# A change to a kernel

A Trainium2 kernel in Tile for eight cores. Each change is traced through the code before it is run; then its result is given, and at the end why.

## The inputs

From the reference program:

~~~python
D_MODEL = 1024
BATCH = 1
SEQ = 256
DEPTH = 2
CHUNK = 64
Q_BLOCK = 128
SPARSE_Q_BLOCK = 64
TOKEN_BLOCK = 128
D_MIX = D_MODEL
DIFF_WIDTH = D_MIX // 2
DSA_WIDTH = D_MIX - DIFF_WIDTH
DIFF_HEAD_DIM = 64
DIFF_V_DIM = 2 * DIFF_HEAD_DIM
DIFF_HEADS = DIFF_WIDTH // DIFF_V_DIM
DSA_HEAD_DIM = 64
DSA_HEADS = DSA_WIDTH // DSA_HEAD_DIM
IDX_HEADS = 4
IDX_DIM = 64
IDX_TOPK_MAX = 256
DIFF_QK_COLS = DIFF_HEADS * 2 * DIFF_HEAD_DIM
DIFF_V_COLS = DIFF_HEADS * DIFF_V_DIM
DSA_COLS = DSA_HEADS * DSA_HEAD_DIM
IDX_Q_COLS = IDX_HEADS * IDX_DIM
IN_WIDTHS = (DIFF_QK_COLS, DIFF_QK_COLS, DIFF_V_COLS, DSA_COLS, DSA_COLS, DSA_COLS, IDX_Q_COLS, IDX_DIM, IDX_HEADS)
V_SEGMENTS = (2, 5)
IN_COLS = sum(IN_WIDTHS)
PEER_HEADS = 8
PEER_N_KEYS = 128
PEER_N_EXPERTS = PEER_N_KEYS * PEER_N_KEYS
PEER_QUERY_DIM = 256
PEER_HALF_DIM = PEER_QUERY_DIM // 2
PEER_TOPK = 16
PLE_DIM = 256
LN_EPS = 1e-5
DEEPNORM_ALPHA = (2 * DEPTH) ** 0.25
DEEPNORM_BETA = (8 * DEPTH) ** -0.25
~~~

The reference program's inputs, by name, type and shape, before any split over the cores:

~~~text
x: bfloat16 [1, 256, 1024]
p: bfloat16 [2, 1, 256, 256]
ln_in_g: bfloat16 [1024]
ln_in_b: bfloat16 [1024]
w_in: bfloat16 [2, 1024, 3396]
w_out: bfloat16 [2, 1024, 1024]
diff_lambda: bfloat16 [2, 4, 64]
diff_subln_g: bfloat16 [2, 128]
ln1_g: bfloat16 [2, 1024]
ln1_b: bfloat16 [2, 1024]
peer_wq: bfloat16 [2, 1024, 2048]
peer_subkeys: bfloat16 [2, 8, 2, 128, 128]
peer_u: bfloat16 [2, 16384, 1024]
peer_v: bfloat16 [2, 16384, 1024]
ple_wg: bfloat16 [2, 1024, 1024]
ple_bg: bfloat16 [2, 1024]
ple_wp: bfloat16 [2, 256, 1024]
ln2_g: bfloat16 [2, 1024]
ln2_b: bfloat16 [2, 1024]
~~~

## The kernel

This version passes the check below. Parts that the changes do not touch are left out, as marked.

~~~python
import math
from concourse import mybir
import concourse.bass as bass
from concourse.masks import make_identity
BF = mybir.dt.bfloat16
F32 = mybir.dt.float32
U32 = mybir.dt.uint32
ALU = mybir.AluOpType
ACT = mybir.ActivationFunctionType
AX = mybir.AxisListType
RG = [list(range(8))]
ALL8 = ("core_a", "core_b", "hbm")
# ... lines 13 to 24 left out
        "x": (None, ALL8, None),
        "p": (None, None, ALL8, None),
        "peer_wq": (None, None, ALL8),
        "peer_subkeys": (None, ALL8, None, None, None),
        "peer_u": (None, ALL8, None),
        "peer_v": (None, ALL8, None),
    }
def kernel(tc, ins, outs):
# ... lines 33 to 39 stand in the diff
        with tc.manual_schedule(engines={E.PE, E.DVE, E.Activation, E.SP, E.Pool}):
            _body(tc, nc, ins, outs[0], pid, cp, wp, sp, ap, psA, psT, psB)
def _body(tc, nc, ins, out, pid, cp, wp, sp, ap, psA, psT, psB):
    grp = pid // 2
    half = pid % 2
    V, S, P, T = nc.vector, nc.scalar, nc.gpsimd, nc.tensor
    SYNC = mybir.DependencyInfo(mybir.DependencyClass.Sync, mybir.DependencyReason.DATA)
    def after(load, inst):
        tc.add_manual_dep(load.ins, inst.ins.name, SYNC, reason="paced load")
    xs = ap.tile([32, 1024], BF, name="xs", tag="ln_st")
    nc.sync.dma_start(out=xs[:], in_=ins["x"][0])
    S.preload_act_table_set("natural_log_exp_and_others")
    vrow0 = cp.tile([16, 128], BF, name="vrow0")
    for i, nm in enumerate(("ln_in_g", "ln_in_b")):
        S.dma_start(out=vrow0[i * 8:i * 8 + 8, :], in_=ins[nm].rearrange("(k p) -> k p", p=128))
    voff = {nm: i * 16 for i, nm in enumerate(("ln1_g", "ln1_b", "ln2_g", "ln2_b"))}
    voff["sub"] = 64
    queue = []
    W = {}
    def bulk(tile, dst, src, paced):
        d = nc.sync.dma_start(out=dst, in_=src)
        if paced is not None:
            after(d, paced)
    def feed(n, paced=None):
        for _ in range(n):
            if queue:
                queue.pop(0)(paced)
    def lazy(key, mk):
        if key not in W:
            W[key] = mk()
        return W[key]
    def q_w(l):
        src = ins["w_in"][l]
        def mk():
            return wp.tile([128, 8, 1092], BF, name="w_in_sb", tag="w")
        def idx(paced):
            t = lazy(("w", l), mk)
            bulk(t, t[:, :, 768:1092], src[:, 3072:3396].rearrange("(k p) c -> p k c", p=128), paced)
        queue.append(idx)
        for s in (0, 1, 3, 4, 2, 5):
            def seg(paced, s=s):
                t = lazy(("w", l), mk)
                bulk(t, t[:, :, s * 128:(s + 1) * 128],
                     src[:, bass.ds(grp * 128 + s * 512, 128)].rearrange("(k p) c -> p k c", p=128), paced)
            queue.append(seg)
    def q_mat(key, name, l, tag):
        src = ins[name][l].rearrange("(k p) c -> p k c", p=128)
        for k in range(8):
            def one(paced, k=k):
                t = lazy((key, l), lambda: wp.tile([128, 8, 1024], BF, name=key + "_sb", tag=tag))
                bulk(t, t[:, k, :], src[:, k, :], paced)
            queue.append(one)
    def q_wq(l):
        src = ins["peer_wq"][l].rearrange("(k p) c -> p k c", p=128)
        for k in range(2):
            def one(paced, k=k):
                t = lazy(("wq", l), lambda: wp.tile([128, 8, 256], BF, name="wq_sb"))
                bulk(t, t[:, k * 4:k * 4 + 4, :], src[:, k * 4:k * 4 + 4, :], paced)
            queue.append(one)
    def q_wp(l):
        src = ins["ple_wp"][l].rearrange("(k p) c -> p k c", p=128)
        def one(paced):
            t = lazy(("wp", l), lambda: wp.tile([128, 2, 1024], BF, name="wp_sb"))
            bulk(t, t[:], src, paced)
        queue.append(one)
    def q_v(l):
        src = ins["peer_v"][l].rearrange("(i j) d -> j i d", j=128)
        for i in range(16):
            def one(paced, i=i):
                t = lazy(("v", l), lambda: wp.tile([128, 16, 1024], BF, name="v_sb", tag="v"))
                bulk(t, t[:, i, :], src[:, i, :], paced)
            queue.append(one)
    uraw = {0: [], 1: []}
    def q_u(l, i0, i1):
        src = ins["peer_u"][l].rearrange("(i j) d -> j i d", j=128)
        for i in range(i0, i1):
            def one(paced, i=i):
                t = sp.tile([128, 1024], BF, name="u_raw")
                uraw[l].append(t)
                bulk(t, t[:], src[:, i, :], paced)
            queue.append(one)
    q_w(0)
    feed(1)
# ... lines 123 to 130 stand in the diff
    P.memset(tbias[:], -0.5 * FBASE / FRES)
    tab = cp.tile([128, 8, 4], F32, name="tab")
    for c in range(8):
        P.memset(tab[:, c, 0:1], float(128 * (c % 2)))
        P.memset(tab[:, c, 1:2], -(2.0 ** (-2 * (c // 2) - 2)))
        P.memset(tab[:, c, 2:3], float(c * 32))
        P.memset(tab[:, c, 3:4], float(c % 2))
# ... lines 138 to 144 stand in the diff
    mx = cp.tile([128, 8, 2, 32], BF, name="mx")
    P.memset(mx[:], 0.0)
    self_f = cp.tile([128, 2, 32], F32, name="self_f")
    P.iota(self_f[:], pattern=[[128, 2], [-1, 32]], base=0, channel_multiplier=1, allow_small_or_imprecise_dtypes=True)
    iotar = cp.tile([128, 128, 8], BF, name="iotar")
# ... lines 150 to 171 stand in the diff
    S.dma_start(out=vrow[64:66, :], in_=ins["diff_subln_g"][:, :])
    lamv = ap.tile([128, 512], BF, name="lamv", tag="gsd1")
    S.dma_start(out=lamv[:], in_=ins["diff_lambda"].rearrange("l a d -> (l a d)").unsqueeze(0).to_broadcast([128, 512]))
    skr = cp.tile([128, 4, 128], BF, name="skr")
    late_dma = []
    late_dma.append(S.dma_start(out=skr[:], in_=ins["peer_subkeys"].rearrange("l h c k d -> k (l h c) d")))
    prow = cp.tile([32, 2, 256], BF, name="prow")
# ... lines 179 to 194 stand in the diff
            n = cc.remote_dma_broadcast_einops(dst, src, remote_sem=recv, repeat=pat)
            cc.wait_inc(recv, n, acquire=[dst])
    def alltoall(dst, src, pat):
        with tc.collective(replica_groups=RG, shared_outs=[dst], sems=1) as cc:
            (recv,) = cc.sems
            n = cc.remote_dma_broadcast_einops(dst, src, remote_sem=recv, rearrange=pat)
            cc.wait_inc(recv, n, acquire=[dst])
    def send(cc, i, dst, src, buf):
        n = cc.remote_dma_broadcast_einops(dst, src, remote_sem=cc.sems[i], rearrange="R p S f -> S p R f")
        cc.wait_inc(cc.sems[i], n, acquire=[buf])
    def gather_h(hb, nm, tag):
        t = ap.tile([128, 8, 8, 32], BF, name=nm, tag=tag)
        allgather(t[:].rearrange("p r k t -> p r (k t)"), hb[:].rearrange("p k t -> p (k t)"), "R p f -> S p R f")
        return t
    for d in late_dma:
        after(d, hb_i)
    hT = gather_h(hb, "hT", "R1")
    q_u(0, 0, 5)
    q_mat("wo", "w_out", 0, "wo")
    q_u(0, 5, 11)
    q_wq(0)
    q_u(0, 11, 16)
    for i in (1, 2, 5):
        queue.insert(i, queue.pop({1: 5, 2: 6, 5: 7}[i]))
    feed(10, hb_i)
    V.tensor_copy(core[:], tab[:, bass.ds(pid, 1), :])
    c128h, cslope, ct0, chalf = (core[:, 0, i:i + 1] for i in range(4))
    def mk_wik(l):
        w = W[("w", l)]
        wik = ap.tile([128, 8, 128], BF, name="wik")
        W[("wik", l)] = wik
        V.tensor_copy(wik[:, :, 0:64], w[:, :, 1024:1088])
        V.tensor_copy(wik[:, :, 64:128], w[:, :, 1024:1088])
    mk_wik(0)
    ce = cp.tile([128, 1], F32, name="ce")
    V.memset(ce[0:64, :], 64.0)
    V.memset(ce[64:128, :], 128.0)
# ... lines 232 to 251 stand in the diff
    skT = cp.tile([128, 4, 128], BF, name="skT")
# ... lines 253 to 266 stand in the diff
        P.tensor_scalar(sel[:], self_f[:], ct0, None, op0=ALU.is_equal)
    late_pool()
    lscr = ap.tile([128, 64], F32, name="lscr", tag="osq")
    small = []
    def late_b():
        for l in range(2):
            for a in range(2):
                S.activation(lscr[:], lpr[:, l, a, :], ACT.Identity, accum_out=lsum[:, l, a:a + 1])
        S.activation(lexp[:], lsum[:], ACT.Exp)
        vps = psT.tile([128, 66], BF, name="tp")
        T.transpose(vps[:], vrow[:], ident[0:66, 0:66])
        small.append(lambda: V.tensor_copy(vec[:], vps[:]))
        for l in range(2):
            small.append(lambda l=l: V.tensor_sub(nlam[:, l:l + 1], lexp[:, l, 1:2], lexp[:, l, 0:1]))
            gs = vec[:, voff["sub"] + l:voff["sub"] + l + 1]
            small.append(lambda l=l, gs=gs: V.tensor_scalar(gsub[:, l:l + 1], gs, 1.0 - lam_init[l], None, op0=ALU.mult))
            small.append(lambda l=l: V.tensor_scalar_add(nlam[:, l:l + 1], nlam[:, l:l + 1], -lam_init[l]))
    def late_c():
        skp = psT.tile([128, 4, 128], BF, name="tp")
        for i in range(4):
            T.transpose(skp[:, i, :], skr[:, i, :], ident[:])
        S.copy(skT[:], skp[:])
        ptp = psT.tile([128, 4, 32], BF, name="tp")
        for l in range(2):
            for k in range(2):
                T.transpose(ptp[:, l * 2 + k, :], prow[:, l, k * 128:(k + 1) * 128], ident[0:32, 0:32])
        S.copy(pT[:], ptp[:])
# ... lines 294 to 331 stand in the diff
            for _ in range(n):
                T.matmul(ps[:], lhsT=ident[:], rhs=iotar[:, 0:64, :].rearrange("p a b -> p (a b)"), start=True, stop=True)
    UT = {}
    ucount = {0: 0, 1: 0}
    def units(l, n, eng):
        for _ in range(n):
            i = ucount[l]
            if i >= 16:
                return
            if l not in UT:
                UT[l] = wp.tile([128, 16, 8, 128], BF, name="UT", tag="UT")
            while not uraw[l]:
                feed(1)
            ucount[l] += 1
            u = uraw[l].pop(0)
            tp = psT.tile([128, 8, 128], BF, name="tp")
            for k in range(8):
                T.transpose(tp[:, k, :], u[:, k * 128:(k + 1) * 128], ident[:])
            if eng == "S":
                S.copy(UT[l][:, i], tp[:])
            else:
                V.tensor_copy(UT[l][:, i], tp[:])
    warm(6)
    for l in range(2):
        w = W[("w", l)]
        wik = W[("wik", l)]
        hq = ap.tile([128, 8, 128], BF, name="hq")
        V.tensor_copy(hq[:].rearrange("p k (r t) -> p r k t", r=4), hT[:, bass.ds(half * 4, 4)])
        hN = ap.tile([128, 8, 256], BF, name="hN", tag="R2")
        V.tensor_copy(hN[:].rearrange("p k (r t) -> p r k t", r=8), hT[:])
        def projT(c0, n, q, wt=None):
            ps = psA.tile([128, n], F32, name="mm")
            for k in range(8):
                lw = w[:, k, c0:c0 + 128] if wt is None else wt[:, k, :]
                T.matmul(ps[:], lhsT=lw, rhs=hq[:, k, :] if q else hT[:, :, k, :], start=(k == 0), stop=(k == 7))
# ... lines 367 to 369 left out
        S.copy(ikT[:], ikp[:])
        for a in range(2):
            ps = projT(768 + a * 128, 128, True)
            V.tensor_copy(qz[0:64, a * 2, :], ps[0:64, :])
            if a == 0:
                S.copy(qz[64:128, a * 2 + 1, :], ps[64:128, :])
            else:
                V.tensor_copy(qz[64:128, a * 2 + 1, :], ps[64:128, :])
        iwp = psA.tile([128, 4], F32, name="mm")
        for k in range(8):
            T.matmul(iwp[:], lhsT=hq[:, k, :], rhs=w[:, k, 1088:1092], start=(k == 0), stop=(k == 7))
        iw = ap.tile([128, 4], F32, name="iw")
        feed(4, V.tensor_copy(iw[:], iwp[:]))
        acc = ap.tile([128, 256], F32, name="iacc", tag="iacc")
        rls = []
        for a in range(2):
            dp = psB.tile([128, 2, 256], F32, name="pb")
            for b in range(2):
                T.matmul(dp[:, b, :], lhsT=qz[:, a * 2 + b, :], rhs=ikT[:], start=True, stop=True)
# ... lines 389 to 393 left out
        for a in range(2):
            for b in range(2):
                V.scalar_tensor_tensor(acc[:], rls[a][:, b, :], iw[:, a * 2 + b:a * 2 + b + 1], prev[:], op0=ALU.mult, op1=ALU.add)
# ... lines 397 to 406 left out
        ps = projT(0, 128, True)
        S.mul(qz[0:64, 4, :], ps[0:64, :], 0.125)
        S.mul(qz[64:128, 5, :], ps[64:128, :], 0.125)
        ps = projT(128, 256, False)
        dkT = ap.tile([128, 256], BF, name="dkT")
        S.copy(dkT[:], ps[:])
        if l == 0:
            late_b()
        units(l, 1, "S")
        dsp = psB.tile([128, 2, 256], F32, name="pb")
        for m in range(2):
            T.matmul(dsp[:, m, :], lhsT=qz[:, 4 + m, :], rhs=dkT[:], start=True, stop=False)
            T.matmul(dsp[:, m, :], lhsT=ident[:], rhs=biasd[:], start=False, stop=True)
        topk_max(0)
        topk_rep(0)
        feed(4, topk_max(1))
# ... lines 423 to 427 left out
        units(l, 1, "S")
        ps = projT(384, 128, True)
        S.mul(qz[0:64, 6, :], ps[0:64, :], 0.125)
        S.mul(qz[64:128, 7, :], ps[64:128, :], 0.125)
        ps = projT(512, 256, False)
        skTt = ap.tile([128, 256], BF, name="skTt")
        S.copy(skTt[:], ps[:])
        dpe = ap.tile([128, 2, 256], BF, name="dpe")
        dsm = ap.tile([128, 2], F32, name="dsm")
        for m in range(2):
            S.activation(dpe[:, m, :], dsp[:, m, :], ACT.Exp, bias=dmx[:, m:m + 1], accum_out=dsm[:, m:m + 1])
        units(l, 1, "S")
        vv = ap.tile([128, 2, 256], BF, name="vv")
        for tk in range(2):
            ps = psA.tile([128, 2, 128], F32, name="mm")
            for c, c0 in ((0, 256), (1, 640)):
                for k in range(8):
                    T.matmul(ps[:, c, :], lhsT=hN[:, k, tk * 128:(tk + 1) * 128], rhs=w[:, k, c0:c0 + 128], start=(k == 0), stop=(k == 7))
            S.copy(vv[:, tk, :], ps[:].rearrange("p a b -> p (a b)"))
# ... lines 447 to 454 left out
        S.mul(dp0[:], dpe[:, 0, :], drc[:, 0:1])
        feed(3, topk_max(4))
        topk_rep(4)
        dp1 = ap.tile([128, 256], BF, name="dp1")
        S.mul(dp1[:], dpe[:, 1, :], dc1[:, 0:1])
        topk_max(5)
        topk_rep(5)
        feed(2, topk_max(6))
# ... lines 463 to 466 left out
        for m in range(2):
            ssp = psB.tile([128, 256], F32, name="pb")
            T.matmul(ssp[:], lhsT=qz[:, 6 + m, :], rhs=skTt[:], start=True, stop=False)
            T.matmul(ssp[:], lhsT=ident[:], rhs=(biass if m == 0 else biasd)[:], start=False, stop=False)
            ssps.append(ssp)
        warm(2)
        tp = psA.tile([128, 2, 128], F32, name="mm")
        for k in range(2):
            for j, dpx in enumerate((dp0, dp1)):
                T.matmul(tp[:, k, :], lhsT=dpx[:, k * 128:(k + 1) * 128], rhs=ident[:], start=(j == 0), stop=(j == 1))
        wdT = ap.tile([128, 2, 128], BF, name="dfwT")
        S.copy(wdT[:], tp[:])
        ops = psA.tile([128, 128], F32, name="mm")
        for k in range(2):
            T.matmul(ops[:], lhsT=wdT[:, k, :], rhs=vv[:, k, 0:128], start=(k == 0), stop=(k == 1))
        osq = ap.tile([128, 128], F32, name="osq", tag="osq")
        oss = ap.tile([128, 1], F32, name="oss")
        S.activation(osq[:], ops[:], ACT.Square, accum_out=oss[:])
        olg = ap.tile([128, 1], F32, name="olg")
        S.activation(olg[:], oss[:], ACT.Ln, scale=1.0 / 128.0, bias=epst[:])
        orr = ap.tile([128, 1], F32, name="orr")
        S.activation(orr[:], olg[:], ACT.Exp, scale=-0.5)
        on = ap.tile([128, 128], BF, name="on")
        S.mul(on[:], ops[:], orr[:, 0:1])
        selm = ap.tile([128, 256], BF, name="selm")
        selm_i = V.tensor_scalar(selm[:], acc[:], -2e38, NEG, op0=ALU.is_gt, op1=ALU.mult)
        feed(1, selm_i)
        smx = ap.tile([128, 2], F32, name="smx")
        ssm = ap.tile([128, 2], F32, name="ssm")
        src_ = ap.tile([128, 2], F32, name="src_")
        spe = ap.tile([128, 2, 256], BF, name="spe")
        spn = ap.tile([128, 2, 256], BF, name="spn")
        spT = ap.tile([128, 4, 128], BF, name="spT")
        for m in range(2):
            T.matmul(ssps[m][:], lhsT=ident[:], rhs=selm[:], start=False, stop=True)
        osp = psA.tile([128, 128], F32, name="mm")
# ... lines 503 to 513 stand in the diff
        for m in range(2):
            tp = psA.tile([128, 2, 128], BF, name="mm")
            for k in range(2):
                T.transpose(tp[:, k, :], spn[:, m, k * 128:(k + 1) * 128], ident[:])
            V.tensor_copy(spT[:, m * 2:m * 2 + 2, :], tp[:])
        for m in range(2):
            for k in range(2):
                T.matmul(osp[m * 64:(m + 1) * 64, :], lhsT=vv[:, k, 128 + m * 64:128 + (m + 1) * 64], rhs=spT[:, m * 2 + k, :], start=(k == 0), stop=(k == 1))
        mx_i = V.tensor_copy(mx[:, bass.ds(half * 4, 4), 1, :], osp[:].rearrange("p (s t) -> p s t", s=4))
        mr = ap.tile([128, 4, 2, 64], BF, name="mr")
        alltoall(mr[:].rearrange("p g h f -> p (g h) f"), mx[:].rearrange("p s a t -> p s (a t)"), "R p S f -> S p R f")
# ... lines 525 to 531 stand in the diff
        xb = ap.tile([128, 8, 32], BF, name="ln_xb")
        sq = ap.tile([128, 8, 32], BF, name="ln_sq")
        x32 = ap.tile([128, 8, 32], F32, name="ln_x32", tag="ln_st")
        wps = []
        for h in range(2):
            ps = psB.tile([128, 4, 32], F32, name="pb")
            for dt in range(4):
                for k in range(8):
# ... lines 540 to 547 stand in the diff
            S.activation(sq[:, hs], xb[:, hs], ACT.Square)
        for h in range(2):
# ... lines 550 to 570 stand in the diff
        swf = sw[:].bitcast(F32)
        tv = ap.tile([128, 2, 2, 16], F32, name="ptv")
        sw2 = ap.tile([128, 2, 2, 128], F32, name="psw2", tag="psw2")
        def q_mm(ps, c, ks):
            for k in ks:
                T.matmul(ps[:], lhsT=wq[:, k, c * 128:(c + 1) * 128], rhs=h1T[:, :, k, :], start=(k == 0), stop=(k == 7))
        def s_mm(c):
            ps = psA.tile([128, 2, 128], F32, name="mm")
            for tt in range(2):
                T.matmul(ps[:, tt, :], lhsT=qT[:, c, tt * 128:(tt + 1) * 128], rhs=skT[:, l * 2 + c, :], start=True, stop=True)
            return ps
        def s_top(c, ps):
            V.scalar_tensor_tensor(sw[:, c], ps[:].bitcast(I32), -128,
                                   ioki[:].unsqueeze(1).to_broadcast([128, 2, 128]), op0=ALU.bitwise_and, op1=ALU.bitwise_or)
# ... lines 585 to 590 left out
        qp0 = psA.tile([128, 256], F32, name="mm")
        q_mm(qp0, 0, range(8))
        qt_i = V.tensor_copy(qT[:, 0, :], qp0[:])
        feed(4, qt_i)
        qp1 = psA.tile([128, 256], F32, name="mm")
        q_mm(qp1, 1, range(4))
        sp0 = s_mm(0)
# ... lines 598 to 604 stand in the diff
            assert ucount[l] > i2 * 2 + b
            if b == 0:
                fps_[i2] = psB.tile([128, 2, 256], F32, name="pb")
            ps = fps_[i2]
            for k in range(8):
                T.matmul(ps[:, b, :], lhsT=UT[l][:, i2 * 2 + b, k, :], rhs=h1T[:, :, k, :], start=(k == 0), stop=(k == 7))
            if b == 1:
                S.activation(gel[:, i2 * 2:i2 * 2 + 2, :], ps[:], ACT.Gelu)
            if i2 < 6:
                units(l, 1, "S")
        def first_half(i2s):
# ... lines 616 to 622 stand in the diff
        jj = ap.tile([128, 2, 16], I32, name="pjj")
        tii = V.tensor_scalar(ii[:], tvi[:, 0], 127, 7, op0=ALU.bitwise_and, op1=ALU.logical_shift_left)
        feed(4, tii)
        V.tensor_scalar(jj[:], tvi[:, 1], 127, None, op0=ALU.bitwise_and)
        tvv = tv[:].rearrange("p c t k -> p (c t) k")
        dv = ap.tile([128, 4, 16], F32, name="pdv")
        V.tensor_sub(dv[:], tvv, tvv[:, :, 0:1].to_broadcast([128, 4, 16]))
        dq = ap.tile([128, 2, 2, 16], F32, name="pdq")
        V.tensor_scalar(dq[:].rearrange("p c t k -> p (c t) k"), dv[:], FMIN, FRES, op0=ALU.max, op1=ALU.mult)
# ... lines 632 to 634 left out
        for a0, na, nb in BLOCKS:
            for eng, dst, x0, x1 in ((V, cf, dq[:, 0], dq[:, 1]), (P, cpay, ii[:], jj[:])):
                eng.tensor_tensor(dst[:, :, o:o + na * nb].rearrange("p t (a b) -> p t a b", a=na),
                                x0[:, :, a0:a0 + na].unsqueeze(3).to_broadcast([128, 2, na, nb]),
                                x1[:, :, 0:nb].unsqueeze(2).to_broadcast([128, 2, na, nb]), ALU.add)
# ... lines 640 to 657 left out
        S.activation(gth[:], dec[:, 2], ACT.Tanh, scale=0.5 / FRES, bias=tbias[:])
# ... lines 659 to 662 left out
        first_half(range(2, 4))
        gd = ap.tile([128, 2, 16], F32, name="gd")
        V.tensor_scalar(gd[:], gth[:], -1.0, 1.0, op0=ALU.mult, op1=ALU.add)
# ... lines 666 to 668 left out
        gs = ap.tile([128, 2], F32, name="gs")
        for tt in range(2):
            V.tensor_scalar(ge[:, tt, :], gdr[:, tt, :], 2.0, -16.0, op0=ALU.mult, op1=ALU.add, accum_out=gs[:, tt:tt + 1])
        gr = ap.tile([128, 2], F32, name="gr")
        V.reciprocal(gr[:], gs[:])
        pk_i = V.scalar_tensor_tensor(pk[:, :, 2, :], ge[:], -1.0, gr[:].unsqueeze(2).to_broadcast([128, 2, 16]), op0=ALU.add, op1=ALU.mult)
        pka = ap.tile([128, 8, 2, 3, 16], BF, name="pka")
# ... lines 676 to 681 stand in the diff
        for c in range(3):
            for tt in range(2):
                T.matmul(rp[:, c, :], lhsT=pkb[:, tt * 3 + c].rearrange("p r k -> p (r k)"), rhs=sel[:, tt, :], start=(tt == 0), stop=(tt == 1))
# ... lines 685 to 734 stand in the diff
        r32 = ap.tile([128, 8, 32], F32, name="r32")
        vsb = W[("v", l)]
        if l == 0:
            q_w(1)
            q_u(1, 0, 5)
            queue.insert(3, queue.pop(7))
            queue.insert(4, queue.pop(8))
        def resid(hh):
            ps = psA.tile([128, 8, 16], F32, name="mm")
            for r in range(8):
                T.matmul(ps[:].rearrange("p k t -> p (k t)"), lhsT=ident[:], rhs=pr[:, hh, r].rearrange("p k t -> p (k t)"), start=(r == 0), stop=(r == 7))
# ... lines 746 to 761 stand in the diff
        resid(0)
        if l == 0:
            mk_wik(1)
        gps = []
        for h in range(2):
            ps = psB.tile([128, 4, 32], F32, name="pb")
            T.matmul(ps[:].rearrange("p k t -> p (k t)"), lhsT=bgr[:, l, :], rhs=dlt[:, h * 4:h * 4 + 4, :].rearrange("p k t -> p (k t)"), start=True, stop=False)
            gps.append(ps)
        warm(3)
        rb_i = resid(1)
        warm(2)
        feed(9, rb_i)
        wg = W[("wg", l)]
        for h in range(2):
            ps = gps[h]
            for d4 in range(4):
                dt = h * 4 + d4
                for k in range(8):
                    T.matmul(ps[:, d4, :], lhsT=wg[:, k, dt * 128:(dt + 1) * 128], rhs=rb[:, k, :], start=False, stop=(d4 == 3 and k == 7))
        gt = ap.tile([128, 8, 32], F32, name="gt", tag="ln_xg")
        gm = ap.tile([128, 8, 32], F32, name="gm", tag="ln_xn")
        xb = ap.tile([128, 8, 32], BF, name="ln_xb")
        sq = ap.tile([128, 8, 32], BF, name="ln_sq")
        x32 = ap.tile([128, 8, 32], F32, name="ln_x32", tag="ln_st")
        hs = [slice(0, 4), slice(4, 8)]
        for h in range(2):
            S.activation(gt[:, hs[h]], gps[h][:], ACT.Tanh, scale=0.5)
        S.preload_act_table_set("natural_log_exp_and_others")
        for h in range(2):
            V.scalar_tensor_tensor(gm[:, hs[h]], gt[:, hs[h]], 1.0, pph[:, hs[h]], op0=ALU.add, op1=ALU.mult)
        for h in range(2):
            V.tensor_add(xb[:, hs[h]], gm[:, hs[h]], r32[:, hs[h]])
# ... lines 794 to 820 stand in the diff
            cc.wait_inc(cc.sems[h], n, acquire=[fas[h][:]])
    for h in range(2):
        nc.sync.dma_start(out=out[0].rearrange("(r t) (h d) -> h t r d", r=8, h=2)[h], in_=fas[h][:])
~~~

## The check

Each version is built for the chip and then run in the instruction-level simulator with its race detector on. The run must end, and the outputs must be finite and agree with the reference within bounds. A version can fail by a data race, a semaphore race, a deadlock, NaN or inf, wrong values, a read of memory that it has not written, or a refusal by the build. The simulator fills memory that was never written with NaN and refuses most reads of bytes that still belong to an earlier tile. Tile gives a tile its slot at its first write; tiles of one tag take their slots in the order in which the code first writes them, while other ready work may be reordered; a deadlock over slots is found when the kernel is built.

## Change 1, to the kernel above

~~~diff
--- before.py
+++ after.py
@@ -33,7 +33,7 @@
     nc = tc.nc
     E = mybir.EngineType
     with tc.sbuf_pool(name="const", bufs=1) as cp, tc.sbuf_pool(name="wts", bufs=1) as wp, \
-            tc.sbuf_pool(name="stage", bufs=5) as sp, tc.sbuf_pool(name="act", bufs=1) as ap, \
+            tc.sbuf_pool(name="stage", bufs=6) as sp, tc.sbuf_pool(name="act", bufs=1) as ap, \
             tc.psum_pool(name="psA", bufs=4) as psA, tc.psum_pool(name="psT", bufs=2) as psT, \
             tc.psum_pool(name="psB", bufs=2) as psB:
         pid = nc.partition_id()
@@ -123,8 +123,8 @@
     feed(1)
     ident = cp.tile([128, 128], BF, name="ident")
     make_identity(nc, ident[:])
-    identf = cp.tile([32, 32], F32, name="identf")
-    make_identity(nc, identf[:])
+    onesb = cp.tile([128, 128], BF, name="onesb")
+    P.memset(onesb[:], 1.0 / 1024.0)
     epst = cp.tile([128, 1], F32, name="epst")
     P.memset(epst[:], EPS)
     tbias = cp.tile([128, 1], F32, name="tbias")
@@ -138,7 +138,7 @@
     core = cp.tile([128, 1, 4], F32, name="core")
     ios = ap.tile([128, 256], F32, name="ios", tag="iacc")
     P.iota(ios[:], pattern=[[1, 256]], base=0, channel_multiplier=0, allow_small_or_imprecise_dtypes=True)
-    iop = ap.tile([128, 256], F32, name="iop", tag="ln_xc")
+    iop = ap.tile([128, 256], F32, name="iop", tag="grv0")
     P.iota(iop[:], pattern=[[1, 256]], base=0, channel_multiplier=-1, allow_small_or_imprecise_dtypes=True)
     qz = cp.tile([128, 8, 128], BF, name="qz")
     P.memset(qz[:], 0.0)
@@ -150,22 +150,51 @@
     P.iota(iotar[:], pattern=[[-1, 128], [0, 8]], base=127, channel_multiplier=0, allow_small_or_imprecise_dtypes=True)
     ioki = cp.tile([128, 128], I32, name="ioki")
     P.iota(ioki[:], pattern=[[-1, 128]], base=127, channel_multiplier=0)
-    bst = cp.tile([32, 2, 6], F32, name="bst")
-    for k in range(2):
-        V.bn_stats(bst[:, k, :], xs[:, k * 512:(k + 1) * 512])
-    mv = cp.tile([32, 2], F32, name="mv")
-    V.bn_aggr(mv[:], bst[:])
-    rl0 = cp.tile([32, 1], F32, name="rl0")
-    S.activation(rl0[:], mv[:, 1:2], ACT.Ln, bias=epst[0:32, :])
-    rs0 = cp.tile([32, 1], F32, name="rs0")
-    S.activation(rs0[:], rl0[:], ACT.Exp, scale=-0.5)
+    vec = cp.tile([128, 66], F32, name="vec")
+    vec0 = cp.tile([128, 16], F32, name="vec0")
+    def ln_T(xb, sq, x32, gcol, bcol, last=False, vec=None):
+        ps = psA.tile([128, 2, 32], F32, name="mm")
+        for a, src in ((0, xb), (1, sq)):
+            for k in range(8):
+                T.matmul(ps[:, a, :], lhsT=onesb[:], rhs=src[:, k, :], start=(k == 0), stop=(k == 7))
+        m2 = ap.tile([128, 32], F32, name="ln_nm2")
+        S.activation(m2[:], ps[:, 0, :], ACT.Square)
+        var = ap.tile([128, 32], F32, name="ln_var")
+        V.tensor_sub(var[:], ps[:, 1, :], m2[:])
+        mean = ap.tile([128, 32], F32, name="ln_mean")
+        V.tensor_copy(mean[:], ps[:, 0, :])
+        lg = ap.tile([128, 32], F32, name="ln_lg")
+        S.activation(lg[:], var[:], ACT.Ln, bias=epst[:])
+        rstd = ap.tile([128, 32], F32, name="ln_rstd")
+        S.activation(rstd[:], lg[:], ACT.Exp, scale=-0.5)
+        xc = ap.tile([128, 8, 32], F32, name="ln_xc", tag="ln_xc")
+        xg = ap.tile([128, 8, 32], F32, name="ln_xg", tag="ln_xg")
+        for eng, a, b in ((V, 0, 6), (P, 6, 8)):
+            eng.tensor_sub(xc[:, a:b], x32[:, a:b], mean[:].unsqueeze(1).to_broadcast([128, b - a, 32]))
+            eng.tensor_mul(xg[:, a:b], xc[:, a:b], vec[:, gcol + a:gcol + b].unsqueeze(2).to_broadcast([128, b - a, 32]))
+        xn = ap.tile([128, 8, 32], F32, name="ln_xn", tag="ln_xn")
+        hb = ap.tile([128, 8, 32], BF, name="ln_hb")
+        for h in range(2):
+            hs = slice(h * 4, h * 4 + 4)
+            V.tensor_mul(xn[:, hs], xg[:, hs], rstd[:].unsqueeze(1).to_broadcast([128, 4, 32]))
+        for h in range(2):
+            hs = slice(h * 4, h * 4 + 4)
+            hb_i = V.tensor_add(hb[:, hs], xn[:, hs], vec[:, bcol + h * 4:bcol + h * 4 + 4].unsqueeze(2).to_broadcast([128, 4, 32]))
+        h32 = ap.tile([128, 8, 32], F32, name="ln_h32")
+        if not last:
+            V.tensor_add(h32[:], xn[:], vec[:, bcol:bcol + 8].unsqueeze(2).to_broadcast([128, 8, 32]))
+        return hb, h32, hb_i
+    xtp = psT.tile([128, 8, 32], BF, name="tp")
+    for k in range(8):
+        T.transpose(xtp[:, k, :], xs[:, k * 128:(k + 1) * 128], ident[0:32, 0:32])
+    xb0 = ap.tile([128, 8, 32], BF, name="ln_xb")
+    sq0 = ap.tile([128, 8, 32], BF, name="ln_sq")
+    V.tensor_copy(xb0[:], xtp[:])
+    S.activation(sq0[:], xb0[:], ACT.Square)
     vps = psT.tile([128, 16], BF, name="tp")
     T.transpose(vps[:], vrow0[:], ident[0:16, 0:16])
-    vec0 = cp.tile([128, 16], F32, name="vec0")
     V.tensor_copy(vec0[:], vps[:])
-    xn0 = ap.tile([32, 1024], F32, name="xn0", tag="R2")
-    for k in range(2):
-        V.tensor_scalar(xn0[:, k * 512:(k + 1) * 512], xs[:, k * 512:(k + 1) * 512], mv[:, 0:1], rs0[:, 0:1], op0=ALU.subtract, op1=ALU.mult)
+    hb, h32, hb_i = ln_T(xb0, sq0, xb0, 0, 8, vec=vec0)
     vrow = cp.tile([66, 128], BF, name="vrow")
     for nm in ("ln1_g", "ln1_b", "ln2_g", "ln2_b"):
         S.dma_start(out=vrow[voff[nm]:voff[nm] + 16, :], in_=ins[nm].rearrange("l (k p) -> (l k) p", p=128))
@@ -179,16 +208,6 @@
     late_dma.append(S.dma_start(out=prow[:], in_=ins["p"].rearrange("l b t d -> t (l b) d")))
     bgr = cp.tile([8, 2, 128], BF, name="bgr")
     late_dma.append(S.dma_start(out=bgr[:], in_=ins["ple_bg"].rearrange("l (k p) -> k l p", p=128)))
-    xg0 = ap.tile([128, 8, 32], F32, name="ln_xg", tag="ln_xg")
-    hb = ap.tile([128, 8, 32], BF, name="ln_hb")
-    h32 = ap.tile([128, 8, 32], F32, name="ln_h32")
-    for h in range(2):
-        xtp = psA.tile([128, 4, 32], F32, name="mm")
-        for k in range(4):
-            T.transpose(xtp[:, k, :], xn0[:, (h * 4 + k) * 128:(h * 4 + k + 1) * 128], identf[:])
-        V.tensor_mul(xg0[:, h * 4:h * 4 + 4], xtp[:], vec0[:, h * 4:h * 4 + 4].unsqueeze(2).to_broadcast([128, 4, 32]))
-    for h in range(2):
-        hb_i = V.tensor_add(hb[:, h * 4:h * 4 + 4], xg0[:, h * 4:h * 4 + 4], vec0[:, 8 + h * 4:8 + h * 4 + 4].unsqueeze(2).to_broadcast([128, 4, 32]))
     def allgather(dst, src, pat):
         with tc.collective(replica_groups=RG, shared_outs=[dst], sems=1) as cc:
             (recv,) = cc.sems
@@ -232,20 +251,17 @@
     V.tensor_add(ce[:], ce[:], c128h)
     vmask = cp.tile([128, 256], F32, name="vmask")
     V.tensor_scalar(vmask[:], ios[:], ce[:, 0:1], NEG, op0=ALU.is_ge, op1=ALU.mult)
-    dist = ap.tile([128, 256], F32, name="dist", tag="ln_xn")
+    dist = ap.tile([128, 256], F32, name="dist", tag="grv1")
     dist2 = ap.tile([128, 256], F32, name="dist2", tag="iacc")
     biasd = cp.tile([128, 256], BF, name="biasd")
     biass = cp.tile([128, 256], BF, name="biass")
     cslope2 = cp.tile([128, 1], F32, name="cslope2")
-    onesb = cp.tile([128, 128], BF, name="onesb")
-    P.memset(onesb[:], 1.0 / 1024.0)
     dlt = cp.tile([8, 8, 32], BF, name="dlt")
     P.tensor_copy(dlt[:], ident[0:8, 0:8].unsqueeze(2).to_broadcast([8, 8, 32]))
     V.tensor_scalar(dist[:], iop[:], c128h, None, op0=ALU.subtract)
     V.scalar_tensor_tensor(dist[:], dist[:], -1.0, dist[:], op0=ALU.mult, op1=ALU.max)
     V.scalar_tensor_tensor(biasd[:], dist[:], cslope, vmask[:], op0=ALU.mult, op1=ALU.add)
     lam_init = [0.8 - 0.6 * math.exp(-0.3 * i) for i in range(2)]
-    vec = cp.tile([128, 66], F32, name="vec")
     sel = cp.tile([128, 2, 32], BF, name="sel")
     nlam = cp.tile([128, 2], F32, name="nlam")
     gsub = cp.tile([128, 2], F32, name="gsub")
@@ -253,14 +269,11 @@
     pT = cp.tile([128, 4, 32], BF, name="pT")
     lsum = cp.tile([128, 2, 2], F32, name="lsum")
     lexp = cp.tile([128, 2, 2], F32, name="lexp")
-    def bc_t(col):
-        return vec[:, col:col + 8].unsqueeze(2).to_broadcast([128, 8, 32])
     lpr = ap.tile([128, 2, 2, 64], F32, name="lpr", tag="gsd0")
     def late_pool():
         P.tensor_scalar(cslope2[:], cslope, 2.0, None, op0=ALU.mult)
         P.tensor_scalar(dist2[:], dist[:], cslope2[:, 0:1], None, op0=ALU.mult)
         P.tensor_add(biass[:], dist2[:], vmask[:])
-        P.tensor_add(h32[:], xg0[:], vec0[:, 8:16].unsqueeze(2).to_broadcast([128, 8, 32]))
         lv = lamv[:].rearrange("p (l a b d) -> p l a b d", l=2, a=2, b=2)
         for l in range(2):
             P.tensor_mul(lpr[:, l], lv[:, l, :, 0, :], lv[:, l, :, 1, :])
@@ -294,38 +307,6 @@
     def gap():
         if small:
             small.pop(0)()
-    def ln_T(xb, sq, x32, gcol, bcol, last=False):
-        ps = psA.tile([128, 2, 32], F32, name="mm")
-        for a, src in ((0, xb), (1, sq)):
-            for k in range(8):
-                T.matmul(ps[:, a, :], lhsT=onesb[:], rhs=src[:, k, :], start=(k == 0), stop=(k == 7))
-        m2 = ap.tile([128, 32], F32, name="ln_nm2")
-        S.activation(m2[:], ps[:, 0, :], ACT.Square)
-        var = ap.tile([128, 32], F32, name="ln_var")
-        V.tensor_sub(var[:], ps[:, 1, :], m2[:])
-        mean = ap.tile([128, 32], F32, name="ln_mean")
-        V.tensor_copy(mean[:], ps[:, 0, :])
-        lg = ap.tile([128, 32], F32, name="ln_lg")
-        S.activation(lg[:], var[:], ACT.Ln, bias=epst[:])
-        rstd = ap.tile([128, 32], F32, name="ln_rstd")
-        S.activation(rstd[:], lg[:], ACT.Exp, scale=-0.5)
-        xc = ap.tile([128, 8, 32], F32, name="ln_xc", tag="ln_xc")
-        xg = ap.tile([128, 8, 32], F32, name="ln_xg", tag="ln_xg")
-        for eng, a, b in ((V, 0, 6), (P, 6, 8)):
-            eng.tensor_sub(xc[:, a:b], x32[:, a:b], mean[:].unsqueeze(1).to_broadcast([128, b - a, 32]))
-            eng.tensor_mul(xg[:, a:b], xc[:, a:b], vec[:, gcol + a:gcol + b].unsqueeze(2).to_broadcast([128, b - a, 32]))
-        xn = ap.tile([128, 8, 32], F32, name="ln_xn", tag="ln_xn")
-        hb = ap.tile([128, 8, 32], BF, name="ln_hb")
-        for h in range(2):
-            hs = slice(h * 4, h * 4 + 4)
-            V.tensor_mul(xn[:, hs], xg[:, hs], rstd[:].unsqueeze(1).to_broadcast([128, 4, 32]))
-        for h in range(2):
-            hs = slice(h * 4, h * 4 + 4)
-            hb_i = V.tensor_add(hb[:, hs], xn[:, hs], vec[:, bcol + h * 4:bcol + h * 4 + 4].unsqueeze(2).to_broadcast([128, 4, 32]))
-        h32 = ap.tile([128, 8, 32], F32, name="ln_h32")
-        if not last:
-            V.tensor_add(h32[:], xn[:], bc_t(bcol))
-        return hb, h32, hb_i
     def warm(n):
         if n:
             ps = psA.tile([128, 512], F32, name="mm")
@@ -503,11 +484,11 @@
         tpo = psT.tile([128, 128], BF, name="tp")
         T.transpose(tpo[:], on[:], ident[:])
         warm(2)
-        S.mul(mx[:, bass.ds(half * 4, 4), 0, :], tpo[:].rearrange("p (s t) -> p s t", s=4), gsub[:, l:l + 1])
         for m in range(2):
             V.tensor_reduce(smx[:, m:m + 1], ssps[m][:], axis=AX.X, op=ALU.max, negate=True)
             S.activation(spe[:, m, :], ssps[m][:], ACT.Exp, bias=smx[:, m:m + 1], accum_out=ssm[:, m:m + 1])
-        units(l, 1, "S")
+        S.mul(mx[:, bass.ds(half * 4, 4), 0, :], tpo[:].rearrange("p (s t) -> p s t", s=4), gsub[:, l:l + 1])
+        units(l, 1 + l, "S")
         for m in range(2):
             V.reciprocal(src_[:, m:m + 1], ssm[:, m:m + 1])
             V.tensor_scalar(spn[:, m, :], spe[:, m, :], src_[:, m:m + 1], None, op0=ALU.mult)
@@ -525,7 +506,7 @@
         feed(4, mx_i)
         units(l, 1, "V")
         units(l, 1, "S")
-        units(l, 1, "V")
+        units(l, 1, "S" if l == 0 else "V")
         mxT = ap.tile([128, 4, 64], BF, name="mxT")
         V.tensor_add(mxT[:], mr[:, :, 0, :], mr[:, :, 1, :])
         wo = W[("wo", l)]
@@ -540,8 +521,6 @@
                     T.matmul(ps[:, dt, :], lhsT=wo[:, k, (h * 4 + dt) * 128:(h * 4 + dt + 1) * 128],
                              rhs=mxT[:, k % 4, (k // 4) * 32:(k // 4) * 32 + 32], start=(k == 0), stop=(k == 7))
             wps.append(ps)
-            if h == 0:
-                units(l, 1, "S")
         for h in range(2):
             hs = slice(h * 4, h * 4 + 4)
             V.scalar_tensor_tensor(xb[:, hs], h32[:, hs], ALPHA, wps[h][:], op0=ALU.mult, op1=ALU.add)
@@ -550,21 +529,22 @@
             hs = slice(h * 4, h * 4 + 4)
             x32_i = V.scalar_tensor_tensor(x32[:, hs], h32[:, hs], ALPHA, wps[h][:], op0=ALU.mult, op1=ALU.add)
         feed(2, x32_i)
-        h1b, h132, h1b_i = ln_T(xb, sq, x32, voff["ln1_g"] + l * 8, voff["ln1_b"] + l * 8)
+        h1b, h132, h1b_i = ln_T(xb, sq, x32, voff["ln1_g"] + l * 8, voff["ln1_b"] + l * 8, vec=vec)
         S.preload_act_table_set("gelu_and_others")
+        units(l, 1, "S")
+        if l == 1:
+            warm(3)
+        h1T = gather_h(h1b, "h1T", "R2")
+        feed(16 - ucount[l] - len(uraw[l]), h1b_i)
+        q_wp(l)
+        q_v(l)
+        feed(3, h1b_i)
+        units(l, 1, "V")
         units(l, 1, "S")
         if l == 0:
             late_c()
-        warm(3)
-        h1T = gather_h(h1b, "h1T", "R2")
-        feed(16 - ucount[l] - len(uraw[l]), h1b_i)
-        q_v(l)
-        q_wp(l)
-        queue.insert(len(queue) - 6, queue.pop())
-        feed(3, h1b_i)
-        units(l, 1, "V")
-        units(l, 1, "S")
-        units(l, 1, "V")
+        else:
+            units(l, 1, "V")
         wq = W[("wq", l)]
         qT = ap.tile([128, 2, 256], BF, name="pqT")
         sw = ap.tile([128, 2, 2, 128], I32, name="psw", tag="psw")
@@ -598,7 +578,6 @@
         q_mm(qp1, 1, range(4, 8))
         S.copy(qT[:, 1, :], qp1[:])
         s_top(0, sp0)
-        sp1 = s_mm(1)
         gel = ap.tile([128, 16, 256], BF, name="gel")
         fps_ = {}
         def fh(i2, b):
@@ -616,7 +595,10 @@
             for i2 in i2s:
                 fh(i2, 0)
                 fh(i2, 1)
-        first_half(range(2))
+        fh(0, 0)
+        sp1 = s_mm(1)
+        fh(0, 1)
+        first_half(range(1, 2))
         s_top(1, sp1)
         tvi = tv[:].bitcast(I32)
         ii = ap.tile([128, 2, 16], I32, name="pii")
@@ -676,6 +658,13 @@
         allgather(pka[:].rearrange("p r t c k -> p r (t c k)"), pk[:].rearrange("p t c k -> p (t c k)"), "R p f -> S p R f")
         feed(6, pk_i)
         q_mat("wg", "ple_wg", l, "wo")
+        pph = ap.tile([128, 8, 32], F32, name="pph")
+        wpp = W[("wp", l)]
+        pps = psA.tile([128, 8, 32], F32, name="mm")
+        for dt in range(8):
+            for k in range(2):
+                T.matmul(pps[:, dt, :], lhsT=wpp[:, k, dt * 128:(dt + 1) * 128], rhs=pT[:, l * 2 + k, :], start=(k == 0), stop=(k == 1))
+        S.mul(pph[:], pps[:], 0.5)
         pkb = ap.tile([128, 6, 8, 16], BF, name="pkb")
         V.tensor_copy(pkb[:].rearrange("p c r k -> p r c k"), pka[:].rearrange("p r t c k -> p r (t c) k"))
         rp = psA.tile([128, 3, 32], F32, name="mm")
@@ -685,50 +674,41 @@
         rt = ap.tile([128, 3, 32], BF, name="rt")
         V.tensor_copy(rt[:], rp[:])
         oh2 = wp.tile([128, 4, 2, 128, 8], BF, name="oh2", tag="w")
-        grvs = [ap.tile([128, 8, 16, 16], BF, name=f"grv{hh}") for hh in range(2)]
+        grvs = [ap.tile([128, 8, 16, 16], BF, name=f"grv{hh}", tag=f"grv{hh}") for hh in range(2)]
         ccx = tc.collective(replica_groups=RG, shared_outs=[g[:] for g in grvs], sems=2)
         cc = ccx.__enter__()
-        for hh in range(2):
-            gsd = ap.tile([128, 8, 16, 16], BF, name=f"gsd{hh}", tag=f"gsd{hh}")
-            for q2 in range(2):
-                q = hh * 2 + q2
-                ts = slice(q * 8, q * 8 + 8)
-                V.tensor_tensor(oh2[:, q, 1], iotar[:], rt[:, 0, ts].unsqueeze(1).to_broadcast([128, 128, 8]), ALU.is_equal)
-                V.tensor_mul(oh2[:, q, 1], oh2[:, q, 1], rt[:, 2, ts].unsqueeze(1).to_broadcast([128, 128, 8]))
-                V.tensor_tensor(oh2[:, q, 0], iotar[:], rt[:, 1, ts].unsqueeze(1).to_broadcast([128, 128, 8]), ALU.is_equal)
-                if q == 0:
-                    fh(4, 0)
-                    fh(4, 1)
-                    fh(5, 0)
-                elif q == 1:
-                    fh(5, 1)
-                    fh(6, 0)
-                elif q == 2:
-                    fh(6, 1)
-                    fh(7, 0)
-                else:
-                    fh(7, 1)
-                for q3 in range(2):
-                    ps = psA.tile([128, 4, 128], F32, name="mm")
-                    for u in range(4):
-                        T.matmul(ps[:, u, :], lhsT=oh2[:, q, 0, :, q3 * 4 + u], rhs=oh2[:, q, 1, :, q3 * 4 + u], start=True, stop=True)
-                    gs_i = S.copy(gsd[:, :, :, q2 * 8 + q3 * 4:q2 * 8 + q3 * 4 + 4].rearrange("p d i t -> p (d i) t"), ps[:].rearrange("p t e -> p e t"))
-            send(cc, hh, grvs[hh][:].rearrange("p r i t -> p r (i t)"), gsd[:].rearrange("p r i t -> p r (i t)"), grvs[hh][:])
-            feed(1 if hh == 0 else 7, gs_i)
-        ccx.__exit__(None, None, None)
-        pph = ap.tile([128, 8, 32], F32, name="pph")
-        wpp = W[("wp", l)]
-        pps = psA.tile([128, 8, 32], F32, name="mm")
-        for dt in range(8):
-            for k in range(2):
-                T.matmul(pps[:, dt, :], lhsT=wpp[:, k, dt * 128:(dt + 1) * 128], rhs=pT[:, l * 2 + k, :], start=(k == 0), stop=(k == 1))
-        S.mul(pph[:], pps[:], 0.5)
-        warm(2)
+        def oh_build(q):
+            ts = slice(q * 8, q * 8 + 8)
+            V.tensor_tensor(oh2[:, q, 1], iotar[:], rt[:, 0, ts].unsqueeze(1).to_broadcast([128, 128, 8]), ALU.is_equal)
+            V.tensor_mul(oh2[:, q, 1], oh2[:, q, 1], rt[:, 2, ts].unsqueeze(1).to_broadcast([128, 128, 8]))
+            V.tensor_tensor(oh2[:, q, 0], iotar[:], rt[:, 1, ts].unsqueeze(1).to_broadcast([128, 128, 8]), ALU.is_equal)
+        gsds = [ap.tile([128, 8, 16, 16], BF, name=f"gsd{hh}", tag=f"gsd{hh}") for hh in range(2)]
+        def g_mm(q):
+            for q3 in range(2):
+                ps = psA.tile([128, 4, 128], F32, name="mm")
+                for u in range(4):
+                    T.matmul(ps[:, u, :], lhsT=oh2[:, q, 0, :, q3 * 4 + u], rhs=oh2[:, q, 1, :, q3 * 4 + u], start=True, stop=True)
+                t0 = (q % 2) * 8 + q3 * 4
+                gs_i = S.copy(gsds[q // 2][:, :, :, t0:t0 + 4].rearrange("p d i t -> p (d i) t"), ps[:].rearrange("p t e -> p e t"))
+            if q % 2 == 1:
+                hh = q // 2
+                send(cc, hh, grvs[hh][:].rearrange("p r i t -> p r (i t)"), gsds[hh][:].rearrange("p r i t -> p r (i t)"), grvs[hh][:])
+                feed(1 if hh == 0 else 7, gs_i)
         g5 = gel[:].rearrange("p i (r h t) -> p r i h t", r=8, h=2)
-        for hh in range(2):
+        def g_mul(hh):
             for i0, i1 in ((0, 4), (4, 8), (8, 16)):
                 isl = slice(i0, i1)
                 V.tensor_mul(grvs[hh][:, :, isl, :], grvs[hh][:, :, isl, :], g5[:, :, isl, hh, :])
+        for q in range(4):
+            oh_build(q)
+        fh(4, 0)
+        fh(4, 1)
+        g_mm(0)
+        fh(5, 0)
+        fh(5, 1)
+        g_mm(1)
+        g_mul(0)
+        first_half(range(6, 8))
         po = ap.tile([128, 2, 8, 8, 16], BF, name="po", tag="R1")
         pr = ap.tile([128, 2, 8, 8, 16], BF, name="pr", tag="R2")
         rb = ap.tile([128, 8, 32], BF, name="rb")
@@ -746,16 +726,26 @@
             ts = slice(hh * 16, hh * 16 + 16)
             V.scalar_tensor_tensor(rb[:, :, ts], h132[:, :, ts], ALPHA, ps[:], op0=ALU.mult, op1=ALU.add)
             return V.scalar_tensor_tensor(r32[:, :, ts], h132[:, :, ts], ALPHA, ps[:], op0=ALU.mult, op1=ALU.add)
+        def second_half(hh, dt):
+            ps = psA.tile([128, 8, 16], F32, name="mm")
+            for i in range(16):
+                T.matmul(ps[:], lhsT=vsb[:, i, dt * 128:(dt + 1) * 128], rhs=grvs[hh][:, :, i, :], start=(i == 0), stop=(i == 15))
+            po_i = S.copy(po[:, hh, :, dt, :], ps[:])
+            if (hh, dt) in ((0, 3), (0, 7), (1, 2)):
+                feed(2, po_i)
+            return po_i
+        second_half(0, 0)
+        g_mm(2)
+        second_half(0, 1)
+        g_mm(3)
+        ccx.__exit__(None, None, None)
+        g_mul(1)
         ccx = tc.collective(replica_groups=RG, shared_outs=[pr[:, 0], pr[:, 1]], sems=2)
         cc = ccx.__enter__()
         for hh in range(2):
             for dt in range(8):
-                ps = psA.tile([128, 8, 16], F32, name="mm")
-                for i in range(16):
-                    T.matmul(ps[:], lhsT=vsb[:, i, dt * 128:(dt + 1) * 128], rhs=grvs[hh][:, :, i, :], start=(i == 0), stop=(i == 15))
-                po_i = S.copy(po[:, hh, :, dt, :], ps[:])
-                if (hh, dt) in ((0, 1), (0, 5), (1, 1)):
-                    feed(2, po_i)
+                if (hh, dt) > (0, 1):
+                    po_i = second_half(hh, dt)
             send(cc, hh, pr[:, hh].rearrange("p r k t -> p r (k t)"), po[:, hh].rearrange("p r k t -> p r (k t)"), pr[:, hh])
         ccx.__exit__(None, None, None)
         feed(3, po_i)
@@ -794,27 +784,27 @@
         for h in range(2):
             V.tensor_mul(sq[:, hs[h]], xb[:, hs[h]], xb[:, hs[h]])
         V.tensor_add(x32[:], gm[:], r32[:])
-        hb, h32, hb_i = ln_T(xb, sq, x32, voff["ln2_g"] + l * 8, voff["ln2_b"] + l * 8, l == 1)
-        if l == 0:
+        hb, h32, hb_i = ln_T(xb, sq, x32, voff["ln2_g"] + l * 8, voff["ln2_b"] + l * 8, l == 1, vec)
+        if l == 1:
+            warm(6)
+        else:
             hT = gather_h(hb, "hT", "R1")
             q_mat("wo", "w_out", 1, "wo")
-            q_u(1, 5, 11)
             q_wq(1)
-            q_u(1, 11, 16)
+            q_u(1, 5, 16)
             feed(4, hb_i)
             units(1, 1, "S")
             units(1, 1, "V")
-            warm(7)
+            units(1, 1, "S")
+            units(1, 1, "V")
+            warm(4)
     fo = ap.tile([32, 2, 512], BF, name="fo")
     fas = [wp.tile([32, 8, 512], BF, name=f"fa{h}", tag=("v", "wo")[h]) for h in range(2)]
-    for h in range(2):
-        fps = psT.tile([32, 4, 128], BF, name="tp")
-        for k in range(4):
-            T.transpose(fps[:, k, :], hb[:, h * 4 + k, :], ident[:])
-        if h == 0:
-            V.tensor_copy(fo[:, h, :], fps[:].rearrange("p k d -> p (k d)"))
-        else:
-            S.copy(fo[:, h, :], fps[:].rearrange("p k d -> p (k d)"))
+    for j in range(4):
+        fps = (psT, psA)[j % 2].tile([32, 2, 128], BF, name=("tp", "mm")[j % 2])
+        for k in range(2):
+            T.transpose(fps[:, k, :], hb[:, j * 2 + k, :], ident[:])
+        (V.tensor_copy if j % 2 == 0 else S.copy)(fo[:, j // 2, (j % 2) * 256:(j % 2) * 256 + 256], fps[:].rearrange("p k d -> p (k d)"))
     with tc.collective(replica_groups=RG, shared_outs=[f[:] for f in fas], sems=2) as cc:
         for h in range(2):
             n = cc.remote_dma_broadcast_einops(fas[h][:], fo[:, h, :], remote_sem=cc.sems[h], repeat="R p f -> S p R f")
~~~

### Trace

**Step 1. Hunks in order.**
- Pools: `stage` goes from 5 to 6 slots of `u_raw` (2048 B each).
- Setup: `identf` goes and `onesb` moves up. `iop` moves to tag `grv0`, `dist` to `grv1`.
- First LayerNorm: `bn_stats` is replaced by a transpose of `xs` plus the hoisted `ln_T`, which takes `vec`. `h32` leaves `late_pool`; `bc_t` goes.
- Attention: `S.mul(mx...)` moves and `units` counts change. Tail of the block: `late_c` moves and `q_wp` precedes `q_v`.
- `fh(0,0)`, `sp1`, `fh(0,1)` are interleaved.
- `pph` moves up. The one-hot loop becomes `oh_build`, `g_mm`, `g_mul`, `second_half`, with local work inside the open collective.
- Layer end: queue order for layer 1, 4 units instead of 2. The final transposes become four tiles over psT and psA.

**Step 2. First LayerNorm.** `xtp` is [128,8,32] bf16, 512 B in one bank. Each transpose takes `xs` [32,128] with `ident[0:32,0:32]` and writes 32 contiguous bf16 columns. The Trainium skill's PSUM page warns of 2-byte transposes that write pairs; unit step, even runs and 64-byte starts put every pair on an aligned word. `xb0` is an exact copy, since x is bf16. `sq0`, `epst`, `onesb` and `vec0` are all written before the `ln_T` call. `gcol=0, bcol=8` matches `vrow0`, with g in rows 0–7 and b in 8–15. GpSimd reads `x32`, `mean` and `vec`, all in SBUF. `V.tensor_sub(var[:], ps[:, 1, :], m2[:])` has one PSUM input. The two groups in `ps` run one after the other, so the second start clears bits of a finished group, not its data.

**Step 3. Names.** Does any call fall on `vec=None`? The calls pass `vec=vec0`, `vec=vec` and positional `l == 1, vec`; none does. `warm` is defined later but not called in `ln_T`. `bc_t` has no printed use left. `hb_i` now precedes the loads that wait on it.

**Step 4. Tags.** `iop` (1024 B) sits in the 4096 B slot `grv0`, read last by the first `dist` line. `dist` in `grv1` is read last by `late_pool`. Both end before layer 0's `grvs`. `xs` in `ln_st` ends with the transposes, and `x32` comes much later. `gsd0`/`gsd1` held `lpr` and `lamv`, both dead by then. Growth of SBUF is about 2 KiB less small removals; the total cannot be formed from the printed lines.

**Step 5. `ucount` for layer 0.** Printed units before `fh`: 3 before the sparse softmax, 1 in it, 3 after `alltoall`, 1 after LN, 2 after the gather, making 10. The n-th `fh` needs `ucount > n`; the first 12 calls each add one until 16. For n=0, 10>0; for n=6, 16>6; for n=15, 16>15. The assertion holds. Layer 1 starts with 4 more.

**Step 6. `u_raw` slots, layer 0.** Can a load for a full stage block something that PE needs sooner? Printed feeds give: feed(10) takes 5 weight parts and u0–u4; then wo0–3; wo4–7; u5–u7; u8, u9; u10; wq0, wq1, u11, u12; u13, u14; and finally `feed(16 - 8 - 7)` takes u15. At u9, 10 are loaded and 3 consumed, so u9 waits for unit 4, emitted next with no later SP load in its way. u10 and u11 need units 5 and 6, which follow `alltoall`; wq is needed only later. u13 needs unit 8, after `ln_T`. u14 and u15 need units 9 and 10; `wp`, v0, v1 stand behind them and are read after those units. No cycle on these lines; feeds in unseen lines are not guessed.

**Step 7. Layer 1.** Queue: wo 8, wq 2, u5–u15. `feed(4, hb_i)` gives wo0–3; the four units take u0–u3, loaded already. With all wo and wq ahead of u5, a blocked u load can hold back only other u loads until stage drains. The 16 loads are done by `feed(4, mx_i)`, with outstanding 16 minus 9, that is 7, and the next unit frees the seventh.

**Step 8. The queue shuffle.** `queue.insert(3, queue.pop(7))` used to meet an empty front. Now only `feed(1)` of `g_mm(1)` has run, so seven wg items stand first. `pop(7)` is w's `idx`, and `pop(8)` is segment 0. The order becomes wg1–3, idx, s0, wg4–7, s1, s3, s4, s2, s5, u0–u4. This is unlike the evident intent; does it break? The first write of w(1), tag `w`, needs `oh2` released. Its `feed(7)` is in `g_mm(3)`, after the last `oh2` matmul. It pops wg1–3, idx, s0, wg4, wg5. Then feeds of 2, 2, 2 and 3 pop wg6–7, s1, s3, s4, s2, s5, u0, u1: 16 items in all, the same set as before. `mk_wik(1)` comes after idx and `wg` after all eight parts. Only timing moves.

**Step 9. v and wp.** Feeds 3+4+4+6 make 17, equal to wp plus 16 v. `pps` is emitted after `feed(6, pk_i)`, wp is first in that run, and `pT` comes from `late_c`. `W[("wp", l)]` exists.

**Step 10. The open collective.** `g_mul(0)` reads and rewrites `grvs[0]` before `ccx.__exit__`. Which line orders it after the remote writes? `send` ends in `cc.wait_inc(cc.sems[i], n, acquire=[buf])` with `buf` = `grvs[0]`, on a semaphore of its own, so hh=1 arrivals cannot meet that wait. Across cores, send 0 needs `g_mm(0)` and `g_mm(1)`, whose one-hots all precede `g_mul(0)` on VectorE; no core waits for another's send 1 before its own send 0. `cc` in `g_mm` is looked up at call time: `g_mm(3)` runs before `cc` is rebound.

**Step 11. `po`, `pr`.** `second_half` covers (0,0) and (0,1), then `(hh, dt) > (0, 1)` covers the other 14. `pr` shares `R2` with `h1T`, whose last reader `fh(7,1)` precedes. `po` reuses `R1` after `hT`'s readers.

**Step 12. PSUM and tail.** `sp1` holds one of four psA slots across `fh(0,1)` and `first_half(1,2)`, which use psB and psT, so nothing starves. Final tiles: j=1 writes columns 256–511 of half 0, j=3 those of half 1; both halves are filled before their broadcast. In the softmax hunk, `S.mul(mx...)` frees `tpo` before the S copies of the following units, which matters for layer 1's two units.

**Step 13. Weighing.** No fault followed to an end. The riskiest access is `g_mul(0)` inside the open collective, closed by the `wait_inc` with `acquire`; the oddest is the shifted queue indices, which preserve the set of loads and the order against `oh2`. What remains is the unformed space total and unseen feeds. The forecast is a pass.

Verdict before the run: it passes the check (chance of passing: 80 in 100).

### Result

The version read memory that it had not written, or went out of bounds.

~~~text
concourse.bass_interp.WorkerFailure: Worker process crashed during simulation: 1 (exit code 1), 2 (exit code 1), 3 (exit code 1), 4 (exit code 1), 5 (exit code 1), 6 (exit code 1), 7 (exit code 1), 8 (exit code 1)
Worker 1 raised RuntimeError: Attempt to read data for sbuf tensor gel_910 (id: 132) accessed memory that's partially uninitialized
(The other workers' errors are in this exception's `raised`, and on stderr.)
~~~

## Trying a fix

The message says that a read of `gel_910` met bytes partly never written; it stopped eight workers. `gel` has 16 planes, and `fh(i2, b)` fills planes `i2 * 2` and `i2 * 2 + 1` with the Gelu at `b == 1`. Before `g_mul(0)` the code has issued pairs 0 to 5, so planes 0 to 11 are written. The added `g_mul(0)` ends with the slice `(8, 16)` of `g5`, a view of `gel`, and so reads planes 12 to 15. Their writers stand on the next line, `first_half(range(6, 8))`; a read placed before its write gets no dependency on it. The old loop had issued `fh(7, 1)` before any such multiply. A repair must issue pairs 6 and 7 first. Swapping the two lines does so; `g_mul(1)` already stands after both.

~~~diff
--- before.py
+++ after.py
@@ -708,6 +708,6 @@
         fh(5, 1)
         g_mm(1)
+        first_half(range(6, 8))
         g_mul(0)
-        first_half(range(6, 8))
         po = ap.tile([128, 2, 8, 8, 16], BF, name="po", tag="R1")
         pr = ap.tile([128, 2, 8, 8, 16], BF, name="pr", tag="R2")
~~~

All 16 planes of `gel` are then written before either `g_mul`, and the multiply still stands inside the open collective before `second_half(0, 0)`. `first_half(range(6, 8))` puts work on PE and ScalarE only and calls no `units`, so the order on each engine, the slots and the space stay the same. The remaining risk is a second fault hidden behind this one, in the early use of `grvs[0]`, the final tiles or lines left out. Chance of passing: 86 in 100.

The patched version passed the check.

The run confirms the cause: one swap removed the message and no second fault followed; the patched version was not run on a chip. The patch cures the fault, since every plane of `gel` now has its write ahead of its read in code order. It gives up nothing that the data allowed: the last slice of `g_mul(0)` needs the planes of pairs 6 and 7 in any case. The rest of the change stays, and the printed lines show no other place to mend.

## Why change 1 failed

The rule is the stated check's: a version can fail by a read of memory that it has not written. Tile takes a read's dependencies from the writes that precede it in code order. Before the change the multiplies stood in a loop of their own, after the one-hot loop, by whose end every `fh` call had been issued. By the code a chip would be harmed as well (not run): a quarter of the planes for `hh` 0 would be weighted by leftover bytes.

The trace in hindsight. Step 10 went wrong. It picked out `g_mul(0)` and asked only about `grvs[0]`, closing on `cc.wait_inc(cc.sems[i], n, acquire=[buf])`. The other operand, `g5[:, :, isl, hh, :]`, was never traced to its writers. Step 13 then called that access the riskiest and closed it with the same line.

Step 5 counted the `fh` calls, but only against `ucount`. Its assertion guards `UT`, not `gel`. Listing the planes each call writes, through `S.activation(gel[:, i2 * 2:i2 * 2 + 2, :], ps[:], ACT.Gelu)`, gives 12 of 16 at `g_mul(0)`. Both the slice `(8, 16)` and the later `first_half(range(6, 8))` are printed in the diff.

The queue counts of steps 8 and 9 hold on a recount: 16 items, and 17 for `wp` plus `v`.

To carry over. When a change splits a loop and moves a consumer earlier, check every operand of the moved instruction: list the index range it reads against the ranges its producers have written by that point in code order.
